# A change to a kernel

A Trainium2 kernel in Tile. Each change is traced through the code before it is run; then its result is given, and at the end why.

## The inputs

From the reference program:

~~~python
D_MODEL = 1024
BATCH = 1
SEQ = 1024
DEPTH = 2
CTX_LEN = 256
GRID_W = 64
N_MIXERS = 3
MIXER_POOL = 0
MIXER_ATTN = 1
MIXER_RET = 2
POOL_WINDOWS = (2, 4, 8, 16)
POOL_GROUP = D_MODEL // 4
ATTN_HEADS = 8
ATTN_KV_HEADS = 2
ATTN_HEAD_DIM = D_MODEL // ATTN_HEADS
ATTN_GROUP = ATTN_HEADS // ATTN_KV_HEADS
Q_BLOCK = 128
ROPE_THETA = 10000.0
RET_HEADS = 4
RET_DK = D_MODEL // RET_HEADS
RET_DV = 2 * D_MODEL // RET_HEADS
RET_CHUNK = 128
D_FF = 2816
CONV_WIDTH = 3
EPS = 1e-6
kernel_name = 'hybrid_pool_gqa_retention_convffn_dit'
_drawn_inputs = setup_inputs
def setup_inputs(seed: int = 0) -> dict:
    key = jax.random.key(seed)
    ks = jax.random.split(key, 22)
    n_pool, n_attn, n_ret = _layer_counts()
    d = D_MODEL
    def nrm(k, shape):
        return jax.random.normal(k, shape, jnp.float32)
    def w(k, shape, fan_in, gain=1.0):
        return nrm(k, shape) * (gain * fan_in ** -0.5)
    def ones_noise(k, shape):
        return 1.0 + 0.05 * nrm(k, shape)
    decay_base = jnp.asarray(np.log(2.0 ** (5 + np.arange(RET_HEADS)) - 1.0).astype(np.float32))
    return {
        'x': nrm(ks[0], (BATCH, SEQ, d)),
        'c': nrm(ks[1], (BATCH, d)),
        'ctx': nrm(ks[2], (BATCH, CTX_LEN, d)),
        'c_ctx': nrm(ks[3], (d,)),
        'ada_w': w(ks[4], (DEPTH, d, 6 * d), d, 0.5),
        'ada_b': 0.01 * nrm(ks[5], (DEPTH, 6 * d)),
        'norm_w': ones_noise(ks[6], (DEPTH, 2, d)),
        'pool_w': w(ks[7], (n_pool, 4, POOL_GROUP, POOL_GROUP), POOL_GROUP),
        'pool_b': 0.01 * nrm(ks[8], (n_pool, d)),
        'pool_scale': ones_noise(ks[9], (n_pool, d)),
        'attn_w_qkv': w(ks[10], (n_attn, d, (ATTN_HEADS + 2 * ATTN_KV_HEADS) * ATTN_HEAD_DIM), d),
        'attn_q_gain': ones_noise(ks[11], (n_attn, ATTN_HEAD_DIM)),
        'attn_k_gain': ones_noise(ks[12], (n_attn, ATTN_HEAD_DIM)),
        'attn_w_o': w(ks[13], (n_attn, ATTN_HEADS * ATTN_HEAD_DIM, d), ATTN_HEADS * ATTN_HEAD_DIM),
        'ret_w_in': w(ks[14], (n_ret, d, 2 * RET_HEADS * RET_DK + 2 * RET_HEADS * RET_DV), d),
        'ret_decay_logit': decay_base[None, None, :] + 0.1 * nrm(ks[15], (n_ret, 2, RET_HEADS)),
        'ret_gn_w': ones_noise(ks[16], (n_ret, RET_HEADS * RET_DV)),
        'ret_w_out': w(ks[17], (n_ret, RET_HEADS * RET_DV, d), RET_HEADS * RET_DV),
        'ffn_w_up': w(ks[18], (DEPTH, d, 2 * D_FF), d),
        'ffn_conv_w': w(ks[19], (DEPTH, CONV_WIDTH, 2 * D_FF), CONV_WIDTH),
        'ffn_conv_b': 0.01 * nrm(ks[20], (DEPTH, 2 * D_FF)),
        'ffn_w_down': w(ks[21], (DEPTH, D_FF, d), D_FF),
    }
def setup_inputs(seed=0):
    import zlib
    import numpy as np
    out = dict(_drawn_inputs(seed))
    spreads = {}
    factors = {'ctx': 8.0,
     'c_ctx': 3.441,
     'ada_b': 3.839,
     'pool_b': 8.0,
     'pool_scale': 3.914,
     'attn_q_gain': 8.0,
     'attn_k_gain': 8.0,
     'ffn_conv_b': 8.0}
    for name, (base, spread) in spreads.items():
        noise = np.random.default_rng([zlib.crc32(name.encode()), seed]).standard_normal(out[name].shape)
        drawn = base * np.exp(spread * noise) if base else spread * noise
        out[name] = __import__('jax').numpy.asarray(drawn.astype(out[name].dtype))
    for name, factor in factors.items():
        out[name] = (out[name] * factor).astype(out[name].dtype)
    return out
~~~

## The kernel

This version passes the check below. Parts that the changes do not touch are left out, as marked.

~~~python
from contextlib import ExitStack
import numpy as np
import concourse.bass as bass
import concourse.tile as tile
from concourse import mybir
from concourse.masks import make_identity
from concourse._compat import with_exitstack
F32 = mybir.dt.float32
F32R = mybir.dt.float32r
AF = mybir.ActivationFunctionType
ALU = mybir.AluOpType
AX = mybir.AxisListType
PSUM = bass.MemoryType.PSUM
DRAM = bass.MemoryType.DRAM
P = 128
D = 1024
KT = D // P
LAT = 1024
CTX = 256
TOK = LAT + CTX
NT = TOK // P
NLT = LAT // P
DFF = 2816
NJ = DFF // P
HEADS = 8
KVH = 2
HD = 128
EPS = 1e-6
GRID_W = 64
ROPE_THETA = 10000.0
WINDOWS = (2, 4, 8, 16)
SEGS = ((0, LAT), (LAT, CTX))
HEAP = 216
TM = 176
CH0 = ((0, 512), (512, 512), (1024, 256))
BAND = sum(P + w - 1 for w in WINDOWS)
BOFF = [sum(P + v - 1 for v in WINDOWS[:g]) for g in range(4)]
EOFF = [sum(v // 2 for v in WINDOWS[:g]) for g in range(4)]
EOFF += [sum(v // 2 for v in WINDOWS) + sum(v // 2 - 1 for v in WINDOWS[:g]) for g in range(4)]
EDGE = sum(v - 1 for v in WINDOWS)
CH1 = ((0, 512), (512, 512))
def _rope_table():
    pos = np.arange(LAT)
    axis = HD // 2
    inv = np.float32(ROPE_THETA) ** (-np.arange(0, axis, 2, dtype=np.float32) / np.float32(axis))
    row = (pos // GRID_W).astype(np.float32)[:, None] * inv
    col = (pos % GRID_W).astype(np.float32)[:, None] * inv
    t = np.concatenate([np.cos(row), np.cos(col), np.sin(row), np.sin(col)], axis=1)
    return np.ascontiguousarray(t.astype(np.float32))
# ... lines 50 to 55 left out
        def block(q, count):
            inside = (p >= q - h) & (p < q + h)
            return inside * (np.float32(1) / count.astype(np.float32)) - (p == q).astype(np.float32)
# ... lines 59 to 66 left out
def backbone(ctx: ExitStack, tc: tile.TileContext, io, out: bass.AP, dbg=None):
    nc = tc.nc
    x_in = io["x"].rearrange("b s d -> (b s) d")
    ctx_in = io["ctx"].rearrange("b s d -> (b s) d")
    ada_w = io["ada_w"]
    dram = ctx.enter_context(tc.tile_pool(name="dram", bufs=1, space=DRAM))
    x2_d = dram.tile([LAT, D], F32, name="x2_d")
    row_d = dram.tile([4, D], F32, name="row_d")
    nc.alloc_sbuf_tensor("arena", [P, HEAP * 256], F32)
    arena0 = nc.sbuf_base - HEAP * 1024
    cp = ctx.enter_context(tc.tile_pool(name="const", bufs=1))
    pp = ctx.enter_context(tc.tile_pool(name="psum", bufs=1, space=PSUM))
    ident = cp.tile([P, P], F32, name="ident")
    ones = cp.tile([P, 2, 32], F32, name="ones")
    c_t = cp.tile([P, KT, 32], F32, name="c_t")
    cols = cp.tile([P, 160], F32, name="cols")
    conv = [cp.tile([P, 4, 2 * NJ], F32, name=f"conv{l}") for l in range(2)]
    gain = cp.tile([P, 2, HD], F32, name="gain")
    mod = cp.tile([P, 2, 6, 2, KT], F32, name="mod")
    zs = cp.tile([P, KT, 2], F32, name="zs")
    mixa = cp.tile([P, 2, KT], F32, name="mixa")
    mixb = cp.tile([P, 2, KT], F32, name="mixb")
    st = cp.tile([P, 4, 16], F32, name="st")
    hs = cp.tile([P, 4, 4, 8], F32, name="hs")
    stt = cp.tile([P, 8, 4], F32, name="stt")
    placed = {}
    psum = pp.tile([P, 8 * 512], F32, name="psum")
    def at(kb, *shape, r=False):
        n, o = int(np.prod(shape)), int(round(kb * 1024))
        key = o, n, r
        if key not in placed:
            placed[key] = nc.alloc_sbuf_tensor_at(
                f"a{o}_{n}{'r' if r else ''}", [P, n], F32R if r else F32, offset=arena0 + o).ap()
        v = placed[key]
        if len(shape) == 2:
            v = v.rearrange("p (a b) -> p a b", b=shape[1])
        elif len(shape) == 3:
            v = v.rearrange("p (a b c) -> p a b c", b=shape[1], c=shape[2])
        return v
    class Ring:
        def __init__(self, items):
            self.items, self.n = list(items), 0
        def __call__(self):
            self.n += 1
            return self.items[(self.n - 1) % len(self.items)]
    def bank(b):
        return psum[:, b * 512 : (b + 1) * 512]
    tm_lat, tm_ctx = at(TM, NLT, D), at(TM + 4 * NLT, NT - NLT, D)
    def tm(i, *cut):
        v = tm_lat[:, i] if i < NLT else tm_ctx[:, i - NLT]
        return v[:, cut[0] : cut[1]] if cut else v
    def tm_pair(i):
        return tm_lat[:, i : i + 2] if i < NLT else tm_ctx
    make_identity(nc, ident)
    nc.gpsimd.memset(ones, 0.0)
    for s in range(2):
        nc.gpsimd.memset(ones[:, s, s : s + 1], 1.0)
    nc.gpsimd.memset(c_t, 0.0)
    def split(hi, lo, src, lo_eng=None):
        nc.scalar.copy(hi, src)
        (lo_eng or nc.gpsimd).tensor_tensor(out=lo, in0=src, in1=hi.bitcast(F32), op=ALU.subtract)
    def mm3(ps, lh, ll, rh, rl, first, last):
        nc.tensor.matmul(ps, lh, rh, start=first, stop=False)
        nc.tensor.matmul(ps, lh, rl, start=False, stop=False)
        nc.tensor.matmul(ps, ll, rh, start=False, stop=last)
    def rstd_a(ss, n_mean, m, r):
        nc.vector.tensor_scalar(out=m, in0=ss, scalar1=1.0 / n_mean, scalar2=EPS, op0=ALU.mult, op1=ALU.add)
        nc.scalar.activation(r, m, AF.Sqrt)
    def rstd_b(m, r, t):
        nc.vector.reciprocal(r, r)
        nc.vector.scalar_tensor_tensor(out=t, in0=m, scalar=-0.5, in1=r, op0=ALU.mult, op1=ALU.mult)
        nc.vector.tensor_tensor(out=t, in0=t, in1=r, op=ALU.mult)
        nc.vector.scalar_tensor_tensor(out=r, in0=t, scalar=1.5, in1=r, op0=ALU.add, op1=ALU.mult)
    def rstd_from(ss, n_mean, m, r, t):
        rstd_a(ss, n_mean, m, r)
        rstd_b(m, r, t)
    ctx.enter_context(tc.manual_schedule())
    todo = []
    def on(t, *fns):
        for fn in fns:
            todo.append((t, len(todo), fn))
    raw = Ring(at(160 + 4 * q, D) for q in range(4))
    dts = [(at(10 * k, TOK, r=True), at(10 * k + 5, TOK, r=True)) for k in range(KT)]
    pwl = [(at(80 + 16 * s, 4, 2, 256, r=True), at(88 + 16 * s, 4, 2, 256, r=True)) for s in range(2)]
    pwr = at(144, 4, 2, 256)
    bw = 2.125
    bands = [at(112 + bw * v, BAND) for v in range(3)]
    scaled = [at(112 + bw * (3 + i), BAND) for i in range(NT)]
    edges = at(139.75, EDGE)
    arow0 = Ring(at(140 + q, 256) for q in range(2))
    stage, ones_t = at(142, P), at(142.5, P)
    mixrow = [at(112 + 4 * s, D) for s in range(2)]
    xh2 = [at(o, D) for o in (120, 124, 128, 132, 136, 112, 116, 144, 96, 100)]
    ys = Ring(at(152 + 4 * q, D) for q in range(2))
    r0, r1 = at(152, P), at(152.5, P)
    rcc = at(155, P)
    rc = [at(153 + 0.5 * q, P) for q in range(4)]
    one = Ring(bank(b) for b in range(7))
    zero = at(156, 512, r=True)[0:1]
    nc.gpsimd.memset(at(158, 512)[0:1], 0.0)
    nc.scalar.copy(zero, at(158, 512)[0:1])
    nc.gpsimd.memset(ones_t, 1.0)
    nc.scalar.dma_start(rcc[0:8], io["c"].rearrange("b (k p) -> (b k) p", p=P))
    nc.scalar.dma_start(rcc[8:16], io["c_ctx"].rearrange("(k p) -> k p", p=P))
    for i in range(NT):
        src = x_in[i * P : (i + 1) * P] if i < NLT else ctx_in[(i - NLT) * P : (i - NLT + 1) * P]
        nc.sync.dma_start(tm(i), src)
        if i == 2:
            nc.sync.dma_start(bands[0], io["band"][:, 0:BAND])
            nc.sync.dma_start(edges, io["band"][:, BAND : BAND + EDGE])
    def rows_load():
        nc.scalar.dma_start(r0[0:48], ada_b_rows(io, 0))
        nc.scalar.dma_start(r0[48:80], io["norm_w"].rearrange("l s (k p) -> (l s k) p", p=P))
        nc.scalar.dma_start(r0[80:88], io["pool_b"].rearrange("l (k p) -> (l k) p", p=P))
        nc.scalar.dma_start(r0[88:96], io["pool_scale"].rearrange("l (k p) -> (l k) p", p=P))
    def rows_load2():
        nc.scalar.dma_start(r1[0:48], ada_b_rows(io, 1))
        for l in range(2):
            nc.scalar.dma_start(rc[2 * l][0:88], io["ffn_conv_w"][l, 0:2].rearrange("t (k p) -> (t k) p", p=P))
            nc.scalar.dma_start(rc[2 * l + 1][0:44], io["ffn_conv_w"][l, 2].rearrange("(k p) -> k p", p=P))
            nc.scalar.dma_start(rc[2 * l + 1][44:88], io["ffn_conv_b"][l].rearrange("(k p) -> k p", p=P))
        nc.scalar.dma_start(gain[:, 0], io["attn_q_gain"].partition_broadcast(P).rearrange("p a b -> p (a b)"))
        nc.scalar.dma_start(gain[:, 1], io["attn_k_gain"].partition_broadcast(P).rearrange("p a b -> p (a b)"))
    loads, loaded = [], {}
    units0 = (1, 2, 0, 4, 3, 5)
    def ada_in(n):
        u, k = units0[n // KT], n % KT
        loaded["a", n] = raw()
        nc.sync.dma_start(loaded["a", n], ada_w[0, k * P : (k + 1) * P, u * D : (u + 1) * D])
    def pw_in():
        for g in range(4):
            nc.sync.dma_start(pwr[:, g], io["pool_w"][0, g].rearrange("(k p) c -> p k c", p=P))
    def pump():
        if loads:
            loads.pop(0)()
    adab = [cols[:, 16:64], cols[:, 112:160]]
    normw = cols[:, 64:96].rearrange("p (l s k) -> p l s k", l=2, s=2)
    poolb = cols[:, 96:104]
    poolscale = cols[:, 104:112]
    def rows_in(src, a, b):
        pt, n = one(), b - a
        nc.tensor.transpose(pt[:, 0:n], src[0:n], ident[0:n, 0:n])
        nc.vector.tensor_copy(cols[:, a:b], pt[:, 0:n])
    def silu_c():
        nc.scalar.activation(c_t[:, :, 0], cols[:, 0:8], AF.Silu)
        nc.scalar.activation(c_t[:, :, 1], cols[:, 8:16], AF.Silu)
    def rows_in2():
        pt = bank(6)
        nc.tensor.transpose(pt[:, 0:48], r1[0:48], ident[0:48, 0:48])
        nc.vector.tensor_copy(cols[:, 112:160], pt[:, 0:48])
        for l in range(2):
            pt = bank(6)
            nc.tensor.transpose(pt[:, 0:88], rc[2 * l][0:88], ident[0:88, 0:88])
            nc.tensor.transpose(pt[:, 88:176], rc[2 * l + 1][0:88], ident[0:88, 0:88])
            nc.vector.tensor_copy(conv[l], pt[:, 0:176].rearrange("p (t k) -> p t k", t=4))
    def to_row(src, n, r, ps, stg):
        nc.tensor.transpose(ps[0 : n * KT, 0:P], src, ident)
        nc.vector.tensor_copy(stg[0 : n * KT], ps[0 : n * KT, 0:P])
        nc.sync.dma_start(row_d[r : r + n].rearrange("s (k p) -> (s k) p", p=P), stg[0 : n * KT])
    def row_in(dst, r):
        nc.sync.dma_start(dst, row_d[r : r + 1].partition_broadcast(P).rearrange("p a b -> p (a b)"))
    def ada_mm(n):
        wt, k, ps = loaded.pop(("a", n)), n % KT, bank(7)[:, 0:256]
        for j in range(4):
            nc.tensor.matmul(
                ps[32 * j : 32 * j + 32], c_t[:, k, :], wt[:, j * 256 : (j + 1) * 256],
                start=k == 0, stop=k == KT - 1, tile_position=(0, 32 * j))
        pump()
    def ada_out(u, pt):
        row = arow0()
        nc.vector.tensor_copy(row, bank(7)[:, 0:256])
        for b in range(2):
            nc.tensor.transpose(pt[:, b * P : (b + 1) * P], row[:, b * P : (b + 1) * P], ident)
        ptv = pt[:, 0:256].rearrange("p (b j r) -> p b j r", b=2, j=4)
        bias = adab[0][:, u * 8 : u * 8 + 8].rearrange("p (j b) -> p b j", b=2)
        for s in range(2):
            nc.vector.tensor_tensor(
                out=mod[:, 0, u, s].rearrange("p (j b) -> p b j", b=2), in0=ptv[:, :, :, s], in1=bias, op=ALU.add)
    def scale_cols(l, sub, streams):
        for s in range(streams):
            m = mod[:, l, 3 * sub + 1, s]
            nc.vector.scalar_tensor_tensor(
                out=m, in0=m, scalar=1.0, in1=normw[:, l, sub], op0=ALU.add, op1=ALU.mult)
    ss, mm_, rs, tt_ = (st[:, q, 0:NT] for q in range(4))
    def square(i, out_, on_act):
        if on_act:
            nc.scalar.activation(out_, tm(i), AF.Square, accum_out=ss[:, i : i + 1])
        else:
            nc.vector.scalar_tensor_tensor(
                out=out_, in0=tm(i), scalar=1.0, in1=tm(i), op0=ALU.mult, op1=ALU.mult, accum_out=ss[:, i : i + 1])
    def rstd_of(a, b):
        rstd_from(ss[:, a:b], D, mm_[:, a:b], rs[:, a:b], tt_[:, a:b])
    def make_bands():
        o = 0
        for v in (1, 2):
            nc.gpsimd.tensor_copy(bands[v], bands[0])
            for g, w in enumerate(WINDOWS):
                n = w // 2 if v == 1 else w // 2 - 1
                q = BOFF[g] + (w // 2 - 1 if v == 1 else P)
                if n:
                    nc.gpsimd.tensor_copy(bands[v][:, q : q + n], edges[:, o : o + n])
                o += n
    def scale_band(i):
        v = 1 if i in (0, NLT) else 2 if i in (NLT - 1, NT - 1) else 0
        nc.vector.tensor_scalar(out=scaled[i], in0=bands[v], scalar1=rs[:, i : i + 1], scalar2=1.0,
                                op0=ALU.mult, op1=ALU.mult)
    def window(kt, o, n):
        g = kt // 2
        w = WINDOWS[g]
        so, sn = next((a, m) for a, m in SEGS if a <= o < a + m)
        tiles = list(range(o // P, (o + n) // P))
        tiles += [i for i in (tiles[0] - 1, tiles[-1] + 1) if so <= i * P < so + sn]
        parts = []
        for i in tiles:
            first = i * P - w // 2 + 1
            a, b = max(first, o), min(i * P + P + w // 2, o + n)
            if a < b:
                parts.append((i, a, b, BOFF[g] - first))
        ps = one()
        nc.tensor.matmul(ps[:, 0:n], zero[:, 0:P], zero[:, 0:n], start=True, stop=False)
        for q, (i, a, b, sh) in enumerate(parts):
            nc.tensor.matmul(ps[:, a - o : b - o], tm(i, kt * P, (kt + 1) * P), scaled[i][:, a + sh : b + sh],
                             start=False, stop=q == len(parts) - 1)
        hi, lo = (d[:, o : o + n] for d in dts[kt])
        split(hi, lo, ps[:, 0:n], nc.vector)
    def fold_scale(s, kt):
        g, b = divmod(kt, 2)
        hi, lo, a = pwl[s][0][:, g, b], pwl[s][1][:, g, b], mod[:, 0, 1, s, kt : kt + 1]
        nc.scalar.activation(hi, pwr[:, g, b], AF.Copy, scale=a)
        nc.vector.scalar_tensor_tensor(out=lo, in0=pwr[:, g, b], scalar=a, in1=hi.bitcast(F32),
                                       op0=ALU.mult, op1=ALU.subtract)
    pairs = Ring(psum[:, q * D : (q + 1) * D] for q in range(3))
    def mix_cols():
        for s in range(2):
            nc.vector.tensor_tensor(out=mixa[:, s], in0=mod[:, 0, 2, s], in1=poolscale, op=ALU.mult)
    def mix_row(s):
        y = ys()
        nc.vector.tensor_tensor(
            out=y.rearrange("p (k c) -> p k c", k=KT), in0=ident[:, None].broadcast_to([P, KT, P]),
            in1=mixa[:, s, :, None].broadcast_to([P, KT, P]), op=ALU.mult)
        for c in (0, 512):
            nc.tensor.matmul(bank(6), ones_t, y[:, c : c + 512], start=True, stop=True)
            nc.scalar.copy(mixrow[s][:, c : c + 512], bank(6))
    def mix(i):
        s = int(i >= NLT)
        ps = pairs()
        for g in range(4):
            for b in range(2):
                hi, lo = (d[:, i * P : (i + 1) * P] for d in dts[2 * g + b])
                mm3(ps[:, g * 256 : (g + 1) * 256], hi, lo, pwl[s][0][:, g, b], pwl[s][1][:, g, b], b == 0, b == 1)
        mixps[i] = ps
    mixps = {}
    def mix_out(i, eng):
        y = ys()
        nc.vector.tensor_tensor(out=y, in0=mixps.pop(i), in1=mixrow[int(i >= NLT)], op=ALU.mult)
        eng.tensor_tensor(out=tm(i), in0=tm(i), in1=y, op=ALU.add)
    def shift_cols(ps):
        for s in range(2):
            sh = mod[:, 0, 0, s]
            for g, w in enumerate(WINDOWS):
                k2 = slice(2 * g, 2 * g + 2)
                nc.vector.tensor_scalar(out=zs[:, k2, s], in0=sh[:, k2], scalar1=float(w), scalar2=1.0 / w,
                                        op0=ALU.mult, op1=ALU.mult)
            nc.vector.tensor_tensor(out=zs[:, :, s], in0=zs[:, :, s], in1=sh, op=ALU.subtract)
        for g in range(4):
            for oc in range(2):
                k = 2 * g + oc
                for b in range(2):
                    nc.tensor.matmul(ps[:, 2 * k : 2 * k + 2], pwr[:, g, b, oc * P : (oc + 1) * P], zs[:, 2 * g + b],
                                     start=b == 0, stop=b == 1)
        psv = ps[:, 0 : 2 * KT].rearrange("p (k s) -> p k s", s=2)
        for s in range(2):
            nc.vector.tensor_tensor(out=mixb[:, s], in0=psv[:, :, s], in1=poolb, op=ALU.add)
            nc.vector.tensor_tensor(out=mixb[:, s], in0=mixb[:, s], in1=mixa[:, s], op=ALU.mult)
    brow = [at(144 + 4 * s, D) for s in range(2)]
    def add_bias(i, eng):
        eng.tensor_tensor(out=tm(i), in0=tm(i), in1=brow[int(i >= NLT)], op=ALU.add)
    def square2(i):
        square(i, xh2[i], True)
    def norm2(i):
        nc.vector.tensor_scalar(out=xh2[i], in0=tm(i), scalar1=rs[:, i : i + 1], scalar2=None, op0=ALU.mult)
    def arrive(n):
        return 21 + 1.64 * (n + 1) + 3.4 * (n >= KT)
    loads += [lambda n=n: ada_in(n) for n in range(5 * KT)]
    loads[KT] = lambda: (pw_in(), ada_in(KT))
    for _ in range(4):
        pump()
    rows_load()
    on(5, lambda: rows_in(rcc, 0, 16), silu_c)
    on(26, lambda: rows_in(r0, 16, 112))
    on(20, rows_load2)
    on(8, make_bands)
    on(42, rows_in2)
    junk = Ring(at(64 + 4 * q, D) for q in range(4))
    for i in range(NT):
        on(4 + 1.65 * i, lambda i=i: square(i, junk(), i % 3 < 2))
    on(12.4, lambda: rstd_of(0, 5))
    on(20.8, lambda: rstd_of(5, NT))
    for i in range(NT):
        on(14 if i < 5 else 22, lambda i=i: scale_band(i))
    for c, (o, n) in enumerate(CH0):
        for kt in range(KT):
            on((16, 25.5, 34)[c] + kt * (1.05, 1.05, 0.55)[c], lambda kt=kt, o=o, n=n: window(kt, o, n))
    for n in range(5 * KT):
        on(arrive(n), lambda n=n: ada_mm(n))
    for q, u in enumerate(units0[:5]):
        on(arrive(KT * q + 7) + 0.1, lambda u=u, q=q: ada_out(u, bank(6) if q else one()))
    on(arrive(7) + 0.2, lambda: scale_cols(0, 0, 2))
    for s in range(2):
        for kt in range(KT):
            on(39 + 3.2 * s + 0.4 * kt, lambda s=s, kt=kt: fold_scale(s, kt))
    t = arrive(15) + 0.2
    on(t, mix_cols, lambda: mix_row(0))
    on(t + 12, lambda: mix_row(1))
    t = arrive(23) + 0.2
    on(t, lambda: shift_cols(bank(6)), lambda: to_row(mixb, 2, 0, bank(6), stage))
    on(t + 0.1, lambda: [row_in(brow[s], s) for s in range(2)])
    on(arrive(31) + 0.2, lambda: scale_cols(0, 1, 2))
    for i in range(NT):
        t = 44 + 4.1 * i
        on(t, lambda i=i: mix(i))
        on(max(t + 3, arrive(15) + 3.5 + 2.4 * i), lambda i=i: mix_out(i, nc.gpsimd))
        on(73 + i if i < 4 else max(78 + i, t + 6), lambda i=i: add_bias(i, nc.vector))
        on(74 + i if i < 4 else max(81 + i, t + 9), lambda i=i: square2(i))
        if i < 4:
            on(81, lambda i=i: norm2(i))
    on(79, lambda: rstd_of(0, 4))
    h2 = {0: (at(0, KT, 512, r=True), at(16, KT, 512, r=True)),
          512: (at(32, KT, 512, r=True), at(48, KT, 512, r=True)),
          LAT: (at(64, KT, CTX, r=True), at(72, KT, CTX, r=True))}
    hfr = Ring(at(152 + 2 * q, 512) for q in range(4))
    last = NJ - 1
    T3 = 0.648
    def ps_up(half, o, n):
        a = half * LAT + o if o < LAT else 2 * LAT + half * CTX + o - LAT
        return psum[:, a : a + n]
    class Ffn:
        def __init__(self, l, h, chunks, segs, raws, wups, wdns, ctx_fold, g_slots, cs, smalls):
            self.l, self.h, self.chunks, self.segs = l, h, chunks, segs
            self.T = sum(n for _, n in chunks)
            self.raws, self.wups, self.wdns, self.ctx_fold = raws, wups, wdns, ctx_fold
            self.g_slots, self.cs, self.small = g_slots, cs, smalls
            self.w_up = io["ffn_w_up"][l].rearrange("(k p) f -> p k f", p=P)
            self.raw, self.wd, self.g, self.c = {}, {}, {}, {}
            self.all_steps = [(half, o, n, k) for half in range(2) for o, n in chunks for k in range(KT)]
        def load(self, j, part):
            wt = self.raws()
            if part < 2:
                c = part * DFF + j * P
                nc.sync.dma_start(wt.rearrange("p (k f) -> p k f", k=KT), self.w_up[:, :, c : c + P])
            else:
                nc.sync.dma_start(wt, io["ffn_w_down"][self.l, j * P : (j + 1) * P])
            self.raw[j, part] = wt
        def split_up(self, j, half):
            split(*self.wups[half], self.raw.pop((j, half)).rearrange("p (k f) -> p k f", k=KT))
        def fold(self, j):
            wt = self.raw[j, 2]
            if self.ctx_fold is not None:
                nc.gpsimd.tensor_tensor(out=self.ctx_fold, in0=wt, in1=self.g2[1], op=ALU.mult)
            nc.gpsimd.tensor_tensor(out=wt, in0=wt, in1=self.g2[0], op=ALU.mult)
        def split_down(self, j, slot=None):
            sl = slot or self.wdns()
            split(*sl[0], self.raw.pop((j, 2)))
            if self.ctx_fold is not None:
                split(*sl[1], self.ctx_fold)
            self.wd[j] = sl
        def up(self, half, o, n, k):
            hh, hlo = self.h[o]
            wh, wl = self.wups[half]
            mm3(ps_up(half, o, n), wh[:, k], wl[:, k], hh[:, k], hlo[:, k], k == 0, k == KT - 1)
        def unit(self, j, i, half):
            gh, gl = self.g[j]
            wh, wl = self.wd[j][int(i >= NLT)]
            ps = self.small()
            c = half * 512
            mm3(ps, gh[:, i * P : (i + 1) * P], gl[:, i * P : (i + 1) * P], wh[:, c : c + 512], wl[:, c : c + 512],
                True, True)
            y = tm(i, c, c + 512)
            nc.vector.tensor_tensor(out=y, in0=y, in1=ps, op=ALU.add)
        def ident(self, j, half, a, b):
            cv, f = conv[self.l], half * NJ + j
            nc.scalar.activation(self.cs[half][:, a:b], ps_up(half, a, b - a), AF.Identity,
                                 scale=cv[:, 1, f : f + 1], bias=cv[:, 3, f : f + 1])
        def taps(self, j, half, a, b):
            cv, f = conv[self.l], half * NJ + j
            so, sn = next((o, n) for o, n in self.segs if o <= a < o + n)
            c = self.cs[half]
            def tap(t, lo, hi, d):
                nc.vector.scalar_tensor_tensor(
                    out=c[:, lo:hi], in0=ps_up(half, lo + d, hi - lo), scalar=cv[:, t, f : f + 1],
                    in1=c[:, lo:hi], op0=ALU.mult, op1=ALU.add)
            return [lambda: tap(0, max(a, so + 1), b, -1), lambda: tap(2, a, min(b, so + sn - 1), 1)]
        def silu(self, a, b):
            nc.scalar.activation(self.cs[0][:, a:b], self.cs[0][:, a:b], AF.Silu)
        def gate(self, j, a, b):
            c0, c1 = (c[:, a:b] for c in self.cs)
            nc.vector.tensor_tensor(out=c0, in0=c0, in1=c1, op=ALU.mult)
            gh, gl = self.g[j]
            split(gh[:, a:b], gl[:, a:b], c0, nc.vector)
        def conv_all(self, j, half):
            for so, sn in self.segs:
                self.ident(j, half, so, so + sn)
            return [op for so, sn in self.segs for op in self.taps(j, half, so, so + sn)]
        def conv_b(self, j, single):
            ops = self.conv_all(j, 1)
            if single and j + 1 < last:
                self.split_down(j)
            for op in ops:
                op()
            self.g[j] = self.g_slots()
            self.gate(j, 0, self.T)
        def units_of(self, j, first=()):
            tiles = list(first) + [i for i in range(self.T // P) if i not in first]
            return [(j, i, half) for i in tiles for half in range(2)]
        def block(self, j, steps, acts, units, lag):
            done = 0
            for si, s in enumerate(steps):
                self.up(*s)
                for a in acts.get(si, ()):
                    a()
                want = len(units) * max(0, si + 1 - lag) // (len(steps) - lag)
                while done < want:
                    self.unit(*units[done])
                    done += 1
        def steady(self, j, steps, units, lag, pops, side, single):
            n = len(steps)
            mid = n // 2
            acts = {}
            def add(si, fn):
                acts.setdefault(si, []).append(fn)
            add(0, lambda: self.load(j + 1, 0))
            if j:
                add(6, lambda: self.split_up(j, 1))
            add(mid, lambda: [self.load(j + 1, p) for p in (1, 2)])
            add(mid + 2, lambda: self.fold(j))
            if not single:
                add(mid + 5, lambda: self.split_down(j))
            used = 1 + max(si for si, st_ in enumerate(steps) if st_[0] == 0)
            add(max(mid + 8, used), lambda: self.split_up(j + 1, 0))
            def conv_a():
                ops = self.conv_all(j, 0)
                gap = max(1, (n - mid - 4) // (len(ops) + 1))
                for q, op in enumerate(ops):
                    add(mid + 1 + gap * (q + 1), op)
                add(mid + 2 + gap * len(ops), lambda: self.silu(0, self.T))
            if j:
                add(mid - 1, conv_a)
            for p in pops:
                add(p, lambda: side and side.pop(0)())
            self.block(j, steps, acts, units, lag)
            if not j:
# ... lines 518 to 520 left out
            self.conv_b(j, single)
    def hl(kb, *shape):
        n = int(np.prod(shape)) / 256
        return at(kb, *shape, r=True), at(kb + n, *shape, r=True)
    f0 = Ffn(0, h2, CH0, SEGS, raw, (hl(80, KT, P), hl(88, KT, P)), Ring([(hl(96, D), hl(104, D))]), at(156, D),
             Ring([hl(112, TOK)]), (at(122, TOK), at(127, TOK)), Ring(bank(b) for b in (5, 6, 7)))
    def play(pe, acts):
        acts = sorted(acts, key=lambda a: a[0])
        t = n = 0
        for dur, fn in pe:
            while n < len(acts) and acts[n][0] <= t + 1e-6:
                acts[n][1]()
                n += 1
            fn()
            t += dur
        for _, fn in acts[n:]:
            fn()
    def span(pe):
        return sum(d for d, _ in pe)
    def ups(f, half, o):
        n = next(n for a, n in f.chunks if a == o)
        return [(T3 * n / 512, lambda k=k: f.up(half, o, n, k)) for k in range(KT)]
    def unit_items(f, us):
        return [(T3, lambda u=u: f.unit(*u)) for u in us]
    def zip_items(a, b):
        return [x for p in zip(a, b) for x in p]
    def conv_acts(f, j, half, a, b, t):
        tp_ = f.taps(j, half, a, b)
        r = [(t, lambda: f.ident(j, half, a, b)), (t + 0.7, tp_[0]), (t + 1.3, tp_[1])]
        if half == 0:
            r.append((t + 2.0, lambda: f.silu(a, b)))
        return r
    co, ce = LAT, 511
    f0.raws, f0.g[0] = raw, f0.g_slots()
    loads += [lambda p=p: f0.load(0, p) for p in range(2)]
    loads += [lambda n=n: ada_in(n) for n in range(5 * KT, 6 * KT)]
    loads += [lambda: f0.load(0, 2)] + [lambda p=p: f0.load(1, p) for p in range(3)]
    for _, _, fn in sorted(todo, key=lambda e: e[:2]):
        fn()
    if dbg is not None:
        for i in range(NT):
            nc.sync.dma_start(dbg[0, i * P : (i + 1) * P], tm(i))
    turn_no = [0]
    def turn_h2(o, n, kt, banks):
        pt = banks()
        a = o // P
        for q in range(n // P):
            nc.tensor.transpose(pt[:, q * P : (q + 1) * P], xh2[a + q][:, kt * P : (kt + 1) * P], ident)
        s = 0 if o < LAT else 1
        sc, sh = mod[:, 0, 4, s, kt : kt + 1], mod[:, 0, 3, s, kt : kt + 1]
        hi, lo = (h[:, kt] for h in h2[o])
        f = hfr()[:, 0:n]
        nc.vector.tensor_scalar(out=f, in0=pt[:, 0:n], scalar1=sc, scalar2=sh, op0=ALU.mult, op1=ALU.add)
        nc.scalar.activation(hi, pt[:, 0:n], AF.Identity, scale=sc, bias=sh)
        eng = nc.gpsimd if turn_no[0] % 2 else nc.vector
        eng.tensor_tensor(out=lo, in0=f, in1=hi.bitcast(F32), op=ALU.subtract)
        turn_no[0] += 1
    def split_first(part):
        f0.split_up(0, part)
        pump()
    def ada_last(k):
        ada_mm(5 * KT + k)
        if k == KT - 1:
            ada_out(5, bank(7)[:, 256:512])
            to_row(mod[:, 0, 5], 2, 0, bank(7), stage)
            for s in range(2):
                row_in(g2rows[s], s)
    tp = Ring(bank(b) for b in (5, 6, 7))
    g2rows = [at(148 + 4 * s, D) for s in range(2)]
    f0.g2 = g2rows
    t3, t2 = Ring(bank(b) for b in (5, 6, 3)), Ring(bank(b) for b in (5, 6))
    turns = [(0.44, lambda kt=kt, o=o: turn_h2(o, 512, kt, t3)) for o in (0, 512) for kt in range(KT)]
    turns += [(0.22, lambda kt=kt: turn_h2(co, CTX, kt, t2)) for kt in range(KT)]
    ada5 = [(0.5, lambda k=k: ada_last(k)) for k in range(KT)]
    order = ups(f0, 0, 0) + ups(f0, 1, 0) + ups(f0, 0, 512) + ups(f0, 0, co) + ups(f0, 1, 512) + ups(f0, 1, co)
    pe = turns[:3]
    for n, item in enumerate(order):
        pe += [item] + turns[n + 3 : n + 4]
        if n % 2 and n >= 11:
            pe += ada5[(n - 11) // 2 : (n - 9) // 2]
    acts = [(0, lambda: split_first(0)), (0, lambda: split_first(1))]
    acts += [(0.1, lambda: rstd_of(4, NT))] + [(i - 2, lambda i=i: norm2(i)) for i in range(4, NT)]
    acts += conv_acts(f0, 0, 0, 0, ce, 12) + conv_acts(f0, 0, 1, 0, ce, 21)
    acts += conv_acts(f0, 0, 0, ce, LAT, 29) + conv_acts(f0, 0, 0, co, TOK, 33)
# ... lines 605 to 613 left out
    def ada_load(n):
        if n < len(ada_list):
            u, k = ada_list[n]
            nc.sync.dma_start(arow[n % 2], ada_w[1, k * P : (k + 1) * P, u * D : (u + 1) * D])
    def ada_op(n):
        u, k = ada_list[n]
        streams = 2 if u < 2 else 1
        ops = []
        for s in range(streams):
            acc = accs[s if streams == 2 else u % 2]
            def op(s=s, acc=acc):
                cc, wt = c_t[:, k, s : s + 1], arow[n % 2]
                if k == 0:
                    nc.vector.tensor_scalar(out=acc, in0=wt, scalar1=cc, scalar2=None, op0=ALU.mult)
                else:
                    nc.vector.scalar_tensor_tensor(out=acc, in0=wt, scalar=cc, in1=acc, op0=ALU.mult, op1=ALU.add)
                if s == streams - 1:
                    ada_load(n + 2)
            ops.append(op)
        if k == KT - 1:
            ops += ada_reduce(u, streams)
        return ops
    def ada_reduce(u, streams):
        av = [accs[s if streams == 2 else u % 2] for s in range(streams)]
        row = av[0][:, 0:256]
        bias = adab[1][:, u * 8 : u * 8 + 8].rearrange("p (j b) -> p b j", b=2)
        def add_up():
            ps = f0.small()[:, 0:256]
            for s, acc in enumerate(av):
                for j in range(4):
                    nc.tensor.matmul(
                        ps[32 * j : 32 * j + 32], ones[:, s], acc[:, j * 256 : (j + 1) * 256],
                        start=s == 0, stop=s == streams - 1, tile_position=(0, 32 * j))
            nc.vector.tensor_copy(row, ps)
        def turn():
# ... lines 649 to 652 left out
            for s in range(streams):
                nc.vector.tensor_tensor(out=mod[:, 1, u, s].rearrange("p (j b) -> p b j", b=2), in0=ptv[:, :, :, s],
                                        in1=bias, op=ALU.add)
            if u in (1, 4):
                scale_cols(1, u // 3, streams)
        ops = [add_up, turn]
        if u in rows:
            ops.append(lambda: to_row(mod[:, 1, u, 0], 1, rows[u], f0.small(), av[0][:, 256 : 256 + P]))
        return ops
    for n in range(len(ada_list)):
        side += ada_op(n)
# ... lines 664 to 668 left out
    NQKV = (HEADS + 2 * KVH) * HD
    w_qkv = io["attn_w_qkv"][0].rearrange("(k p) f -> p k f", p=P)
    wq = {2: hl(0, KT, 512), 0: hl(32, KT, 512), 1: (at(80, KT, 512, r=True), at(64, KT, 512, r=True))}
    h1s = [hl(148, KT, P), hl(96, KT, P)]
    xh_, xf_ = at(104, D), at(108, D)
    kth, ktl = hl(112, KVH, TOK)
    NH = HEADS + KVH
# ... lines 676 to 680 left out
    def wq_load(cg, q):
        wt = raw().rearrange("p (k f) -> p k f", k=2)
        nc.sync.dma_start(wt, w_qkv[:, 2 * q : 2 * q + 2, cg * 512 : (cg + 1) * 512])
        wraws[cg, q] = wt
    def wq_split(cg, q, eng=None):
        hi, lo = (w[:, 2 * q : 2 * q + 2] for w in wq[cg])
        split(hi, lo, wraws.pop((cg, q)), eng)
    def stream(i):
        return int(i >= NLT)
    def norm_a(i, xh):
        nc.scalar.activation(xh, tm(i), AF.Square, accum_out=st[:, 0, i : i + 1])
        rstd_a(st[:, 0, i : i + 1], D, st[:, 1, i : i + 1], st[:, 2, i : i + 1])
    def norm_b(i, xh):
        rstd_b(st[:, 1, i : i + 1], st[:, 2, i : i + 1], st[:, 3, i : i + 1])
        nc.scalar.activation(xh, tm(i), AF.Copy, scale=st[:, 2, i : i + 1])
# ... lines 696 to 711 left out
    def prep_a(i):
        if i < NLT:
            nc.sync.dma_start(x2_d[i * P : (i + 1) * P], tm(i))
        if dbg is not None:
            nc.sync.dma_start(dbg[1, i * P : (i + 1) * P], tm(i))
        norm_a(i, xh_)
    def rope_in(i):
        nc.sync.dma_start(css[i % 2].rearrange("p a b -> p (a b)"), io["rope"][i * P : (i + 1) * P])
    def prep_s(i):
        norm_b(i, xh_)
    def prep_b(i, on_act=False):
        turn_tile(i, 1, 0, xh_, xf_, *h1s[i % 2], tp, on_act)
    mmb = Ring(bank(b) for b in (4, 0, 1, 2, 3))
    def project(i, cg, bank_=None):
# ... lines 726 to 728 left out
        ps = []
        def mm(k):
            if not k:
                ps.append(mmb() if bank_ is None else bank_)
            mm3(ps[0], hh[:, k], hlo[:, k], wh[:, k], wl[:, k], k == 0, k == KT - 1)
        def evac():
            if cg < 2:
                nc.scalar.copy(qk[:, 4 * cg : 4 * cg + 4].rearrange("p h d -> p (h d)"), ps[0])
            else:
                nc.scalar.copy(qk[:, HEADS:NH].rearrange("p h d -> p (h d)"), ps[0][:, 0:256])
                nc.scalar.copy(vlat[:, i] if i < NLT else vc[:, i - NLT], ps[0][:, 256:512])
        return [(T3, lambda k=k: mm(k)) for k in range(KT)] + [(0, evac)]
    def shape_qk(i, which, part):
        lat = i < NLT
        h0, h1 = (0, HEADS) if which == "q" else (HEADS, NH)
# ... lines 744 to 773 left out
    def turn_q(i, banks):
        for hf in range(2):
            pt = banks()
            for q in range(4):
                nc.tensor.transpose(pt[:, q * P : (q + 1) * P], qks[i % 2][:, 4 * hf + q], ident)
            nc.scalar.copy(tm(i, hf * 512, (hf + 1) * 512), pt)
    def turn_k(i):
        pt = tp()
        for q in range(KVH):
            nc.tensor.transpose(pt[:, q * P : (q + 1) * P], qks[i % 2][:, HEADS + q], ident)
        kv_ = pt[:, 0 : KVH * P].rearrange("p (h t) -> p h t", h=KVH)
        split(kth[:, :, i * P : (i + 1) * P], ktl[:, :, i * P : (i + 1) * P], kv_, nc.vector)
# ... lines 786 to 788 left out
    f0.g[last] = hl(64, TOK)
    def shape_acts(i, which, *times):
        n = 3 if i < NLT else 2
        return [(t, lambda p=p: shape_qk(i, which, p)) for p, t in enumerate(times[:n])]
# ... lines 793 to 819 left out
        more = i + 1 < NLT
# ... lines 821 to 846 left out
    NHG = HEADS // KVH
    NU = NLT * KVH
# ... lines 849 to 856 left out
    def q_split(u):
        i, kv = divmod(u, KVH)
        qh, ql = qsp1 if u == 1 else qsp[u % 2]
        split(qh, ql, tm(i, kv * 512, (kv + 1) * 512).rearrange("p (h t) -> p h t", h=NHG))
    def score(u, h):
        i, kv = divmod(u, KVH)
        qh, ql = qsp1 if u == 1 else qsp[u % 2]
        par = h % 2
        parts = ((0, 512), (512, 512), (1024, 256)) if par == 0 else ((256, 512), (768, 512), (0, 256))
        if not u:
            parts = sorted(parts, key=lambda c: (c[0] < LAT <= c[0] + c[1], c[0]))
        for o, n in parts:
            mm3(psum[:, par * TOK + o : par * TOK + o + n], qh[:, h], ql[:, h],
                kth[:, kv, o : o + n], ktl[:, kv, o : o + n], True, True)
    def soft_max(u, h):
        par = h % 2
        pb, s_ = probs[(4 * u + h) % len(probs)], stt[:, 4 * (u % 2) + h]
        nc.vector.tensor_scalar(out=pb, in0=psum[:, par * TOK : (par + 1) * TOK], scalar1=-1.0, scalar2=None,
                                op0=ALU.mult, op1=ALU.min, accum_out=s_[:, 0:1])
    def soft_exp(u, h):
        pb, s_ = probs[(4 * u + h) % len(probs)], stt[:, 4 * (u % 2) + h]
        nc.scalar.activation(pb, pb, AF.Exp, scale=-1.0, bias=s_[:, 0:1], accum_out=s_[:, 1:2])
    def soft_div(u, h):
        pb, s_ = probs[(4 * u + h) % len(probs)], stt[:, 4 * (u % 2) + h]
        nc.vector.reciprocal(s_[:, 2:3], s_[:, 1:2])
        nc.gpsimd.tensor_scalar(out=pb, in0=pb, scalar1=s_[:, 2:3], scalar2=1.0, op0=ALU.mult, op1=ALU.mult)
    turned = {}
    def turn_p(n):
        u, k = divmod(n, NT)
        pt = ptb()
        for h in range(NHG):
            nc.tensor.transpose(pt[:, h * P : (h + 1) * P], probs[(4 * u + h) % len(probs)][:, k * P : (k + 1) * P], ident)
        turned[n] = pts()
        split(*turned[n], pt, nc.vector)
    def pv(n):
        u, k = divmod(n, NT)
        i, kv = divmod(u, KVH)
        ph, pl = turned.pop(n)
        mm3(bank(7), vh[:, k, kv * HD : (kv + 1) * HD], vl[:, k, kv * HD : (kv + 1) * HD], ph, pl, k == 0, k == NT - 1)
        if k == NT - 1:
            nc.scalar.copy(tm(i, kv * 512, (kv + 1) * 512), bank(7))
    wos = {}
    def wo_load(k):
        wos[k] = woraw()
        nc.sync.dma_start(wos[k], io["attn_w_o"][0, k * P : (k + 1) * P])
    def wo_split(k):
        split(woh[:, k], wol[:, k], wos.pop(k))
    def v_split(a, b, src):
        split(vh[:, a:b], vl[:, a:b], src, nc.vector)
    LOOK = 3
    TS, TT = 2.5 * T3, 0.44
# ... lines 908 to 919 left out
    NTOT = NU * NT
# ... lines 921 to 967 left out
    def out_split(i):
        split(*osp[i % 2], tm(i).rearrange("p (h t) -> p h t", h=KT))
    def out_half(i, half):
        oh, ol = osp[i % 2]
        ps = mmb()
        c = half * 512
        for k in range(KT):
            mm3(ps, oh[:, k], ol[:, k], woh[:, k, c : c + 512], wol[:, k, c : c + 512], k == 0, k == KT - 1)
        v = tm(i, c, c + 512)
        nc.vector.tensor_tensor(out=v, in0=ps, in1=grow[:, c : c + 512], op=ALU.mult)
        nc.vector.tensor_tensor(out=v, in0=v, in1=xr[:, c : c + 512], op=ALU.add)
    def turn3(i):
        hi, lo = (h[:, :, (i % 4) * P : (i % 4 + 1) * P] for h in h3[i // 4 * 512])
        turn_tile(i, 1, 1, xh_, xf_, hi, lo, tp)
    def xr_load(i):
        nc.sync.dma_start(xr, x2_d[i * P : (i + 1) * P])
# ... lines 984 to 1005 left out
    f1.raws = Ring(at(o, D) for o in (96, 100, 140, 144))
# ... lines 1007 to 1029 left out
    play(pe, acts)
def ada_b_rows(io, l):
    return io["ada_b"][l].rearrange("(k p) -> k p", p=P)
_INS = ["x", "c", "ctx", "c_ctx", "ada_w", "ada_b", "norm_w", "pool_w", "pool_b", "pool_scale",
        "attn_w_qkv", "attn_q_gain", "attn_k_gain", "attn_w_o",
        "ffn_w_up", "ffn_conv_w", "ffn_conv_b", "ffn_w_down"]
def kernel(**inputs):
# ... lines 1037 to 1042 left out
    arrays, io = {}, {}
    for name, a in given.items():
        arrays[f"in_{name}_dram"] = a
        io[name] = nc.dram_tensor(f"in_{name}_dram", a.shape, mybir.dt.from_np(a.dtype), kind="ExternalInput").ap()
    out = nc.dram_tensor("out_0_dram", (1, LAT, D), F32, kind="ExternalOutput").ap()
# ... lines 1048 to 1052 left out
~~~

## The check

Each version is built for the chip and then run in the instruction-level simulator with its race detector on. The run must end, and the outputs must be finite and agree with the reference within bounds. A version can fail by a data race, a semaphore race, a deadlock, NaN or inf, wrong values, a read of memory that it has not written, or a refusal by the build. The simulator fills memory that was never written with NaN and refuses most reads of bytes that still belong to an earlier tile. Tile gives a tile its slot at its first write; tiles of one tag take their slots in the order in which the code first writes them, while other ready work may be reordered; a deadlock over slots is found when the kernel is built.

## Change 1, to the kernel above

~~~diff
--- before.py
+++ after.py
@@ -166,39 +166,51 @@
     nc.gpsimd.memset(at(158, 512)[0:1], 0.0)
     nc.scalar.copy(zero, at(158, 512)[0:1])
     nc.gpsimd.memset(ones_t, 1.0)
-    nc.scalar.dma_start(rcc[0:8], io["c"].rearrange("b (k p) -> (b k) p", p=P))
-    nc.scalar.dma_start(rcc[8:16], io["c_ctx"].rearrange("(k p) -> k p", p=P))
     for i in range(NT):
         src = x_in[i * P : (i + 1) * P] if i < NLT else ctx_in[(i - NLT) * P : (i - NLT + 1) * P]
         nc.sync.dma_start(tm(i), src)
         if i == 2:
             nc.sync.dma_start(bands[0], io["band"][:, 0:BAND])
             nc.sync.dma_start(edges, io["band"][:, BAND : BAND + EDGE])
+        if i == 4:
+            nc.sync.dma_start(rcc[0:8], io["c"].rearrange("b (k p) -> (b k) p", p=P))
+            nc.sync.dma_start(rcc[8:16], io["c_ctx"].rearrange("(k p) -> k p", p=P))
     def rows_load():
-        nc.scalar.dma_start(r0[0:48], ada_b_rows(io, 0))
-        nc.scalar.dma_start(r0[48:80], io["norm_w"].rearrange("l s (k p) -> (l s k) p", p=P))
-        nc.scalar.dma_start(r0[80:88], io["pool_b"].rearrange("l (k p) -> (l k) p", p=P))
-        nc.scalar.dma_start(r0[88:96], io["pool_scale"].rearrange("l (k p) -> (l k) p", p=P))
+        nc.sync.dma_start(r0[0:48], ada_b_rows(io, 0))
+        nc.sync.dma_start(r0[48:80], io["norm_w"].rearrange("l s (k p) -> (l s k) p", p=P))
+        nc.sync.dma_start(r0[80:88], io["pool_b"].rearrange("l (k p) -> (l k) p", p=P))
+        nc.sync.dma_start(r0[88:96], io["pool_scale"].rearrange("l (k p) -> (l k) p", p=P))
     def rows_load2():
-        nc.scalar.dma_start(r1[0:48], ada_b_rows(io, 1))
+        nc.sync.dma_start(r1[0:48], ada_b_rows(io, 1))
         for l in range(2):
-            nc.scalar.dma_start(rc[2 * l][0:88], io["ffn_conv_w"][l, 0:2].rearrange("t (k p) -> (t k) p", p=P))
-            nc.scalar.dma_start(rc[2 * l + 1][0:44], io["ffn_conv_w"][l, 2].rearrange("(k p) -> k p", p=P))
-            nc.scalar.dma_start(rc[2 * l + 1][44:88], io["ffn_conv_b"][l].rearrange("(k p) -> k p", p=P))
-        nc.scalar.dma_start(gain[:, 0], io["attn_q_gain"].partition_broadcast(P).rearrange("p a b -> p (a b)"))
-        nc.scalar.dma_start(gain[:, 1], io["attn_k_gain"].partition_broadcast(P).rearrange("p a b -> p (a b)"))
-    loads, loaded = [], {}
+            nc.sync.dma_start(rc[2 * l][0:88], io["ffn_conv_w"][l, 0:2].rearrange("t (k p) -> (t k) p", p=P))
+            nc.sync.dma_start(rc[2 * l + 1][0:44], io["ffn_conv_w"][l, 2].rearrange("(k p) -> k p", p=P))
+            nc.sync.dma_start(rc[2 * l + 1][44:88], io["ffn_conv_b"][l].rearrange("(k p) -> k p", p=P))
+        nc.sync.dma_start(gain[:, 0], io["attn_q_gain"].partition_broadcast(P).rearrange("p a b -> p (a b)"))
+        nc.sync.dma_start(gain[:, 1], io["attn_k_gain"].partition_broadcast(P).rearrange("p a b -> p (a b)"))
+    loads, loaded, used = [], {}, set()
     units0 = (1, 2, 0, 4, 3, 5)
-    def ada_in(n):
-        u, k = units0[n // KT], n % KT
-        loaded["a", n] = raw()
-        nc.sync.dma_start(loaded["a", n], ada_w[0, k * P : (k + 1) * P, u * D : (u + 1) * D])
+    tenant = {}
+    def queue(key, kb, fn):
+        loads.append((tenant.get(kb), fn))
+        tenant[kb] = key
+    def pump(key=None):
+        used.add(key)
+        while loads and loads[0][0] in used:
+            loads.pop(0)[1]()
+    def queue_ada(n, kb):
+        def fn():
+            u, k = units0[n // KT], n % KT
+            loaded[n] = at(kb, D)
+            nc.sync.dma_start(loaded[n], ada_w[0, k * P : (k + 1) * P, u * D : (u + 1) * D])
+            if n == KT - 1:
+                pw_in()
+            if n == KT + 1:
+                rows_load2()
+        queue(n, kb, fn)
     def pw_in():
         for g in range(4):
             nc.sync.dma_start(pwr[:, g], io["pool_w"][0, g].rearrange("(k p) c -> p k c", p=P))
-    def pump():
-        if loads:
-            loads.pop(0)()
     adab = [cols[:, 16:64], cols[:, 112:160]]
     normw = cols[:, 64:96].rearrange("p (l s k) -> p l s k", l=2, s=2)
     poolb = cols[:, 96:104]
@@ -226,12 +238,12 @@
     def row_in(dst, r):
         nc.sync.dma_start(dst, row_d[r : r + 1].partition_broadcast(P).rearrange("p a b -> p (a b)"))
     def ada_mm(n):
-        wt, k, ps = loaded.pop(("a", n)), n % KT, bank(7)[:, 0:256]
+        wt, k, ps = loaded.pop(n), n % KT, bank(7)[:, 0:256]
         for j in range(4):
             nc.tensor.matmul(
                 ps[32 * j : 32 * j + 32], c_t[:, k, :], wt[:, j * 256 : (j + 1) * 256],
                 start=k == 0, stop=k == KT - 1, tile_position=(0, 32 * j))
-        pump()
+        pump(n)
     def ada_out(u, pt):
         row = arow0()
         nc.vector.tensor_copy(row, bank(7)[:, 0:256])
@@ -346,27 +358,26 @@
     def norm2(i):
         nc.vector.tensor_scalar(out=xh2[i], in0=tm(i), scalar1=rs[:, i : i + 1], scalar2=None, op0=ALU.mult)
     def arrive(n):
-        return 21 + 1.64 * (n + 1) + 3.4 * (n >= KT)
-    loads += [lambda n=n: ada_in(n) for n in range(5 * KT)]
-    loads[KT] = lambda: (pw_in(), ada_in(KT))
-    for _ in range(4):
-        pump()
+        return 20.9 + 1.46 * n + 3 * (n >= KT)
+    raw_kb, early, late = (160, 164, 168, 172), (96, 100, 104, 108), (120, 124, 128, 132)
+    for n in range(5 * KT):
+        more = early if n < 2 * KT else late if n < 4 * KT else raw_kb
+        queue_ada(n, (raw_kb + more)[n % 8])
     rows_load()
-    on(5, lambda: rows_in(rcc, 0, 16), silu_c)
+    on(7, lambda: rows_in(rcc, 0, 16), silu_c)
     on(26, lambda: rows_in(r0, 16, 112))
-    on(20, rows_load2)
+    on(42, rows_in2)
     on(8, make_bands)
-    on(42, rows_in2)
     junk = Ring(at(64 + 4 * q, D) for q in range(4))
     for i in range(NT):
-        on(4 + 1.65 * i, lambda i=i: square(i, junk(), i % 3 < 2))
-    on(12.4, lambda: rstd_of(0, 5))
-    on(20.8, lambda: rstd_of(5, NT))
+        on(5 + 1.46 * i, lambda i=i: square(i, junk(), i % 3 < 2))
+    on(12.8, lambda: rstd_of(0, 5))
+    on(20.5, lambda: rstd_of(5, NT))
     for i in range(NT):
-        on(14 if i < 5 else 22, lambda i=i: scale_band(i))
+        on(15 if i < 5 else 22.5, lambda i=i: scale_band(i))
     for c, (o, n) in enumerate(CH0):
         for kt in range(KT):
-            on((16, 25.5, 34)[c] + kt * (1.05, 1.05, 0.55)[c], lambda kt=kt, o=o, n=n: window(kt, o, n))
+            on((15.8, 25, 38)[c] + kt * (1.15, 1.6, 0.7)[c], lambda kt=kt, o=o, n=n: window(kt, o, n))
     for n in range(5 * KT):
         on(arrive(n), lambda n=n: ada_mm(n))
     for q, u in enumerate(units0[:5]):
@@ -374,23 +385,25 @@
     on(arrive(7) + 0.2, lambda: scale_cols(0, 0, 2))
     for s in range(2):
         for kt in range(KT):
-            on(39 + 3.2 * s + 0.4 * kt, lambda s=s, kt=kt: fold_scale(s, kt))
+            on((33.5, 48)[s] + 0.4 * kt, lambda s=s, kt=kt: fold_scale(s, kt))
     t = arrive(15) + 0.2
     on(t, mix_cols, lambda: mix_row(0))
-    on(t + 12, lambda: mix_row(1))
+    on(60, lambda: mix_row(1))
     t = arrive(23) + 0.2
     on(t, lambda: shift_cols(bank(6)), lambda: to_row(mixb, 2, 0, bank(6), stage))
     on(t + 0.1, lambda: [row_in(brow[s], s) for s in range(2)])
     on(arrive(31) + 0.2, lambda: scale_cols(0, 1, 2))
     for i in range(NT):
-        t = 44 + 4.1 * i
+        t = 44 + 3.3 * i
         on(t, lambda i=i: mix(i))
-        on(max(t + 3, arrive(15) + 3.5 + 2.4 * i), lambda i=i: mix_out(i, nc.gpsimd))
-        on(73 + i if i < 4 else max(78 + i, t + 6), lambda i=i: add_bias(i, nc.vector))
-        on(74 + i if i < 4 else max(81 + i, t + 9), lambda i=i: square2(i))
+        t = max(t + 3, 50 + 2.4 * i)
+        on(t, lambda i=i: mix_out(i, nc.gpsimd))
+        t = max(t + 3.5, 66 + 1.2 * i)
+        on(t, lambda i=i: add_bias(i, nc.vector))
+        on(t + 2, lambda i=i: square2(i))
         if i < 4:
-            on(81, lambda i=i: norm2(i))
-    on(79, lambda: rstd_of(0, 4))
+            on(77, lambda i=i: norm2(i))
+    on(75, lambda: rstd_of(0, 4))
     h2 = {0: (at(0, KT, 512, r=True), at(16, KT, 512, r=True)),
           512: (at(32, KT, 512, r=True), at(48, KT, 512, r=True)),
           LAT: (at(64, KT, CTX, r=True), at(72, KT, CTX, r=True))}
@@ -409,8 +422,8 @@
             self.w_up = io["ffn_w_up"][l].rearrange("(k p) f -> p k f", p=P)
             self.raw, self.wd, self.g, self.c = {}, {}, {}, {}
             self.all_steps = [(half, o, n, k) for half in range(2) for o, n in chunks for k in range(KT)]
-        def load(self, j, part):
-            wt = self.raws()
+        def load(self, j, part, slot=None):
+            wt = self.raws() if slot is None else slot
             if part < 2:
                 c = part * DFF + j * P
                 nc.sync.dma_start(wt.rearrange("p (k f) -> p k f", k=KT), self.w_up[:, :, c : c + P])
@@ -551,10 +564,18 @@
             r.append((t + 2.0, lambda: f.silu(a, b)))
         return r
     co, ce = LAT, 511
-    f0.raws, f0.g[0] = raw, f0.g_slots()
-    loads += [lambda p=p: f0.load(0, p) for p in range(2)]
-    loads += [lambda n=n: ada_in(n) for n in range(5 * KT, 6 * KT)]
-    loads += [lambda: f0.load(0, 2)] + [lambda p=p: f0.load(1, p) for p in range(3)]
+    f0.g[0] = f0.g_slots()
+    def queue_ffn(j, part, kb):
+        queue((j, part, 0), kb, lambda: f0.load(j, part, at(kb, D)))
+    for p in range(2):
+        queue_ffn(0, p, raw_kb[p])
+    for n in range(5 * KT, 6 * KT):
+        queue_ada(n, raw_kb[(n + 2) % 4])
+    for n, (j, p) in enumerate(((0, 2), (1, 0), (1, 1), (1, 2))):
+        queue_ffn(j, p, raw_kb[(n + 2) % 4])
+    raw = Ring(at(kb, D) for kb in (168, 172, 160, 164))
+    f0.raws = raw
+    pump()
     for _, _, fn in sorted(todo, key=lambda e: e[:2]):
         fn()
     if dbg is not None:
@@ -577,7 +598,7 @@
         turn_no[0] += 1
     def split_first(part):
         f0.split_up(0, part)
-        pump()
+        pump((0, part, 0))
     def ada_last(k):
         ada_mm(5 * KT + k)
         if k == KT - 1:
~~~

### Trace

1. Hunks in order.
 - `rcc` loads move from the scalar queue to the sync queue, after tile 4. `rows_load` and `rows_load2` also move to sync (`r0` 152, `r1` 152.5, `rc` 153 to 155 KB, `gain`).
 - `loads` becomes pairs (previous tenant, fn). `pump(key)` issues while the head's tenant is in `used`. `queue_ada` fixes slots by KB.
 - `ada_mm` pops `loaded[n]` and calls `pump(n)`.
 - `arrive`, and the slots raw 160 to 176, `early` 96 to 112, `late` 120 to 136; new times for rows, squares, `scale_band` and `window`.
 - New times for `fold_scale`, `mix_row(1)`, `mix`, `mix_out`, `add_bias`, `square2`, `norm2` and `rstd_of(0, 4)`.
 - `Ffn.load` gets `slot`. The ffn loads are queued; `raw` is rebound to start at 168; `pump()` now runs after all the queueing.
 - `split_first` calls `pump((0, part, 0))`.

2. The sync-queue moves. `rcc` is written by DMA before `rows_in(rcc, 0, 16)` is issued in `todo`. `rows_load()` still runs at trace time, ahead of `rows_in(r0, 16, 112)` at 26. The operands are the same plain copies, and the Trainium skill lists simple loads as the sync queue's work. Closed.

3. Does every `loaded.pop(n)` find its key? `pump()` adds `None`, so loads 0 to 7 issue (tenants `None`), and load 8 needs 0. `pw_in` runs with n=7. `ada_mm(0)` frees 8 and `ada_mm(1)` frees 9, bringing `rows_load2` at time 22.36, ahead of `rows_in2` at 42. Middle: `ada_mm(11)` frees 19 (172 KB, tenant 11), then 20 to 23 at once, since 120, 124, 128 and 132 have no tenant; 24 needs 16. `ada_mm(24)` frees 32, `ada_mm(32)` frees 36, `ada_mm(36)` and `(37)` free the ffn loads (0,0) and (0,1), `ada_mm(38)` and `(39)` free 40 and 41. `split_first(0)` and `(1)` free 42 and 43, `ada_mm(40)` frees 44, and `ada_mm(44)` to `(47)` free the last four. No KeyError.

4. Does the new `raw` ring agree with the held slots? (0,2) is at 168, (1,0) at 172, (1,1) at 160, (1,2) at 164. The old count was 54 ring calls, and 54 mod 4 = 2, which is again 168. The two agree. `used` inside `steady` is a local name there, so the set is not touched.

5. `early` slots 96 to 112 share bytes with `pwl[1]` (96 to 112). Their last reader is `ada_mm(15)` at 20.9 + 21.9 + 3 = 45.8. `fold_scale(1, 0)` comes at 48. `fold_scale(0, 0)` at 33.5 follows `scale_cols(0, 0, 2)` at 31.32. `pwr` is read by `fold_scale(1, 7)` at 50.8 and `shift_cols` at 57.68; `brow` overwrites it at 57.78. All in order.

6. `late` slots 120 to 136 share bytes with `scaled[i]`, at `112 + bw * (3 + i)`. `scaled[8]` starts at 112 + 2.125*11 = 135.375 KB, so slot 132 to 136 covers its first 640 bytes, columns 0 to 159. Is it still read when load 23 is issued? Load 23 is issued by `ada_mm(11)` at 20.9 + 16.06 + 3 = 39.96. The context windows run at 38 + 0.7*kt: kt = 0, 1, 2 at 38, 38.7, 39.4, and kt = 3 at 40.1.

7. For `window(3, 1024, 256)`: g = 1, w = 4, BOFF[1] = 129. Tile 8: `first` = 1023, a = 1024, b = 1154, so the columns are 130 to 259. Columns 130 to 159 lie under load 23, issued before it in sorted order. The window therefore multiplies by `ada_w` values in place of the scaled band for context positions 0 to 29, channels 384 to 511. kt = 4 and up start at BOFF[2] = 260, beyond the overlap. The rows of `ada_w` are finite, so this gives wrong values. This is one finding. The latent windows end at 25 + 1.6*7 = 36.2, so `scaled[0]` to `[7]` are finished.

8. The mix phase: are `mixrow` bytes still needed when `square2` writes `xh2`? `xh2[5]` is at 112 (`mixrow[0]`), `xh2[6]` at 116 (`mixrow[1]`). Tile 5: `mix` 60.5, `mix_out` 63.5, `add_bias` max(67, 72) = 72, `square2` 74. The last reader of `mixrow[0]` is `mix_out(7)` at 70.1, which is earlier. Good for 112.

9. Tile 6: `mix` 63.8, `mix_out` max(66.8, 64.4) = 66.8, `add_bias` max(70.3, 73.2) = 73.2, `square2(6)` at 75.2, which writes 116 to 120 with squares of tile 6. `mix_out(8)`: 44 + 26.4 + 3 = 73.4, before it. `mix_out(9)`: 44 + 29.7 + 3 = 76.7, after it, and it reads `mixrow[int(i >= NLT)]` = `mixrow[1]` at 116. Context tile 9 is thus gated by squared activations in all 1024 channels. In the version before, `square2(6)` was at 87 and `mix_out(9)` at 83.9, so the order has been reversed.

10. Could this be a race instead? The trace-time order is write, then read, and the kernel already overlays many `at` views (for example `junk` over `dts`) and depends on the ordering of such accesses. The read then waits for the squares, and the data are ordered and wrong. The squares are finite; tile 9 is normalised later, and `soft_max` subtracts the row extreme before `Exp`, so NaN has no source here.

11. Remaining overlays. `square2(7)` at 76.4 writes 144 (`brow[0]`), whose last reader is `add_bias(7)` at 74.4. `square2(8)` at 78.9 writes 96, after `mix(9)` at 73.7 read `pwl[1]`. `square2(0)` to `(3)` at 68, 69.2, 70.4, 71.6 write 120 to 132, after `ada_mm(28)` to `(31)` at 64.78 to 69.16. `mix_row(0)` at 46 writes `ys` 152, past `rows_in2` at 42. None of these fails.

12. Does the damage reach the output? The context tiles feed keys and values in `project` (partly left out) through `tm(i)`, and `score` reads all 1280 keys. Tile 9 is a tenth of the keys, and the term added to its residual becomes a product with the squares of tile 6. With `attn_q_gain` and `attn_k_gain` scaled by 8, the softmax is sharp, so changed keys alter which value is picked. The error should be far above rounding.

13. Weighing: both clobbers follow from the emission order alone, so they hold on every schedule. The `mixrow[1]` one is the larger; the `scaled[8]` one is met earlier. Nothing found stops the build or the run, and the operations stay ordered. The forecast is finite but wrong outputs.

Verdict before the run: it gives wrong values (chance of passing: 4 in 100).

### Result

The version read memory that it had not written, or went out of bounds.

~~~text
RuntimeError: Attempt to read data for sbuf tensor a138624_538_128 (id: 59) accessed memory that's potentially conflicting with
  - a135168_1024_140 (line 98, id: 71)
~~~

## Trying a fix

Steps 6 and 7 found it: `a138624_538_128`, the tensor read, is `scaled[8]` at 135.375 KB; `a135168_1024_140` is the 132 KB slot of load 23. The context windows must precede `ada_mm(11)`. Step 9's `mixrow[1]` clobber needs `square2(6)` after `mix_out(9)`.

~~~diff
--- before.py
+++ after.py
@@ -378,5 +378,5 @@
     for c, (o, n) in enumerate(CH0):
         for kt in range(KT):
-            on((15.8, 25, 38)[c] + kt * (1.15, 1.6, 0.7)[c], lambda kt=kt, o=o, n=n: window(kt, o, n))
+            on((15.8, 25, 37)[c] + kt * (1.15, 1.6, 0.4)[c], lambda kt=kt, o=o, n=n: window(kt, o, n))
     for n in range(5 * KT):
         on(arrive(n), lambda n=n: ada_mm(n))
@@ -401,5 +401,5 @@
         t = max(t + 3.5, 66 + 1.2 * i)
         on(t, lambda i=i: add_bias(i, nc.vector))
-        on(t + 2, lambda i=i: square2(i))
+        on(t + (2 if i < 6 else 4), lambda i=i: square2(i))
         if i < 4:
             on(77, lambda i=i: norm2(i))
~~~

The context windows now run from 37 to 39.8, after the last latent one at 36.2 and before load 23 at 39.96. `square2(6)` moves to 77.2, past `mix_out(9)` at 76.7; tiles 7 to 9 follow at 78.4, 80.9 and 84.2, all before `rstd_of(4, NT)`. No slot or ring count changes. The remaining risk is an overlay that these two faults hid, most likely in left-out lines; the printed ones appear ordered. Chance of passing: 88 in 100.

The patched version passed the check.

The pass confirms that the two new orders together are enough. It does not prove the `square2` hunk, since no run tested either hunk alone, and the patched version was not run on a chip. The patch cures the fault and keeps the load order. It gives up the wider spacing of the context windows and delays the squares of tiles 7 to 9 too. Queueing `late` behind the windows is another place to mend.

## Why change 1 failed

The deciding rule is the one that the message applies: most reads of bytes that now belong to another tensor are refused, this one included. Before the change, the layer 0 `ada_w` loads stayed in 160 to 176 KB, clear of every `scaled` view. For `mixrow[1]` the rule is emission order: a read gets what the code last wrote there, and the old times put `mix_out(9)` ahead of `square2(6)`.

A chip would be harmed too: by the code's order the window multiplies by `ada_w` values, or races with them (not run).

The trace in hindsight. Steps 6 and 7 found the pair, the time and the columns correctly. The wrong turn is the class: step 7 says "therefore multiplies by `ada_w` values", and step 13 "Nothing found stops the build or the run". Both assume that the simulator hands over the bytes. The check states that it "refuses most reads of bytes that still belong to an earlier tile", and `at` makes a separate named tensor per offset, size and dtype flag, so `scaled[8]` and the slot are two owners.

Step 10 cites `junk` over `dts` as a tolerated overlay. There the old contents are never read again, so it says nothing about a stale read.

The second fault, in step 9, recounts correctly, but the failing run stopped first, and no run showed it alone. It is of another kind: `mixrow[1]` and `xh2[6]` are both `at(116, D)`, one key in `placed` and so one view. No displaced view is read there, and finite wrong values was a fair forecast for that fault alone. The patched version puts that read before the write.

To carry over. When a change puts new writes, loads included, into bytes that other named views of a hand-placed arena still use, list the last read of each old view against the point where the first new write to its bytes is issued. Class most late reads through a displaced view as refused reads in this checker, not as wrong values.
